# A change to a kernel

A Trainium2 kernel in raw Bass. Each change is traced through the code before it is run; then its result is given, and at the end why.

## The inputs

From the reference program:

~~~python
D_MODEL = 1024
BATCH = 1
SEQ = 512
DEPTH = 1
CHUNK = 64
N_META = 16
Q_BLOCK = 128
HEAD_DIM = 64
N_HEADS_FOX = 8
N_HEADS_SB = 8
WIDTH_FOX = N_HEADS_FOX * HEAD_DIM
WIDTH_SB = N_HEADS_SB * HEAD_DIM
D_FF = 2816
CONV_WIDTH = 3
EPS = 1e-6
SPLIT_SIZES = (WIDTH_FOX, WIDTH_FOX, WIDTH_FOX, N_HEADS_FOX,
               WIDTH_SB, WIDTH_SB, WIDTH_SB, D_MODEL, D_MODEL)
PROJ_WIDTH = sum(SPLIT_SIZES)
SPLIT_POINTS = tuple(sum(SPLIT_SIZES[:i + 1]) for i in range(len(SPLIT_SIZES) - 1))
PLE_DIM = 256
GLA_HEADS = 4
GLA_DK = 128
GLA_DV = 256
GLA_LOWRANK = 16
GLA_TAU = 16.0
GLA_CHUNK = 64
DSA_HEADS = 8
DSA_LATENT = 128
IDX_HEADS = 8
IDX_DIM = 64
TOPK_MAX = 256
REL_BUCKETS = 32
REL_MAX_DIST = 128
IN_SIZES = (
    GLA_HEADS * GLA_DK,
    GLA_HEADS * GLA_DK,
    GLA_HEADS * GLA_DV,
    GLA_HEADS * GLA_DV,
    GLA_LOWRANK,
    DSA_HEADS * DSA_LATENT,
    DSA_LATENT,
    IDX_HEADS * IDX_DIM,
    IDX_DIM,
    IDX_HEADS,
    2 * D_MODEL,
)
def setup_inputs(seed=0):
    out = dict(first_inputs(seed))
    for name, value in second_inputs(seed + 1).items():
        if name != "x":
            out[name + "_2"] = value
    return out
def setup_inputs(seed=0):
    import zlib
    import numpy as np
    out = dict(_drawn_inputs(seed))
    spreads = {}
    factors = {'conv_b': 3.174,
     'ffn1_norm_2': 4.269,
     'mix_norm_2': 2.676,
     'gla_alpha_b_2': 7.122,
     'gla_out_norm_2': 6.235,
     'ckv_norm_2': 8.0,
     'ffn2_norm_2': 5.075,
     'ple_norm_2': 8.0}
    for name, (base, spread) in spreads.items():
        noise = np.random.default_rng([zlib.crc32(name.encode()), seed]).standard_normal(out[name].shape)
        drawn = base * np.exp(spread * noise) if base else spread * noise
        out[name] = __import__('jax').numpy.asarray(drawn.astype(out[name].dtype))
    for name, factor in factors.items():
        out[name] = (out[name] * factor).astype(out[name].dtype)
    return out
~~~

## The kernel

This version passes the check below. Parts that the changes do not touch are left out, as marked.

~~~python
import math
from contextlib import ExitStack
import numpy as np
import concourse.bass as bass
from concourse import mybir
F32 = mybir.dt.float32
F32R = mybir.dt.float32r
I32 = mybir.dt.int32
ALU = mybir.AluOpType
ACT = mybir.ActivationFunctionType
AX = mybir.AxisListType
P = 128
D = 1024
KC = D // P
META = 16
SEQ = 512
T1 = SEQ + META
SKIP = META - 2
TAIL = slice(T1 - 32, T1)
OLD = P - META
TN = T1 - SKIP
HALF = 256
XROW = 576
BANK = 512
FF = 2816
FC = FF // P
EPS = 1e-6
NEG = -1e30
UT = 16
# ... lines 30 to 35 left out
U_WOUT = U_O + 4
U_UP = U_WOUT + 4
U_DOWN = U_UP + FC
U_END1 = U_DOWN + FC // 2
U_PLEP = U_END1
U_F1I = U_PLEP + 1
U_F1O = U_F1I + FC
U_GQK = U_F1O + FC // 2
U_GV = U_GQK + 4
# ... lines 45 to 55 left out
U_PLEG = U_F2O + FC // 2
U_END = U_PLEG + 4
(G_PRE, G_MIX, G_FFN, G_POST, G_F1, G_MIX2, G_GLA, G_F2, G_PLE, G_FIN) = range(0, 80, 8)
# ... lines 59 to 63 left out
C_N = C_BF + 1
class Count:
    def __init__(self, eng, sem):
        self.eng, self.sem, self.n, self.turn = eng, sem, 0, 0
    def up(self, ins):
        ins.then_inc(self.sem, 1)
        self.n += 1
        return self.n
    def wait(self, value=None):
        self.eng.wait_ge(self.sem, self.turn + (self.n if value is None else value))
    def enter(self, turns_done, per_turn):
        self.first, self.per = self.n, per_turn
# ... lines 76 to 82 left out
    both = [np.stack(cut[i:i + 2]) for i in range(0, len(cut), 2)]
# ... lines 84 to 102 left out
def layout(v):
# ... lines 104 to 137 left out
    ident, masks, gmask, onehot = shape_constants()
# ... lines 139 to 144 left out
def build(nc, wstream, h0, fw, cvec, alpha_w, rel_bias, p2, ident_c, masks_c, gmask_c, onehot_c, out):
    n_units = wstream.shape[0]
    with ExitStack() as ctx:
        signals = {}
        def sig(name):
            if name not in signals:
                signals[name] = ctx.enter_context(nc.semaphore(name))
            return signals[name]
# ... lines 153 to 159 left out
        raw = [at(f"raw{b}", [P, UT * P]) for b in range(2)]
        whi = [at(f"whi{b}", [P, UT * P], F32R) for b in range(2)]
        wlo = [at(f"wlo{b}", [P, UT * P], F32R) for b in range(2)]
        h = at("h", [P, KC, T1])
        x_at = place["at"]
        xhi, xlo = (at(name, [P, KC, XROW], F32R)[:, :, 0:T1] for name in ("xhi", "xlo"))
# ... lines 166 to 168 left out
        ident = at("ident", [P, P])
        masks_at = place["at"]
        masks = at("masks", [P, 3 * P + META])
        cv = at("cv", [P, C_N])
        per = at("per", [P, 48])
        small = per[:, 42:45]
# ... lines 175 to 181 left out
        madds = masks_r[:, P:2 * P]
        ntri_r = at("ntri_r", [P, P], F32R, offset=temp + 14720)
        neg_r = at("neg_r", [P, 8], F32R, offset=temp + 14720 + 4 * P)[:, 0:1]
        assert 14720 + 4 * P + 32 <= room
# ... lines 186 to 191 stand in the diff
        def chunks1(b, n=2):
            return regions[:, 2 * b:2 * b + n, LO:LO + TN]
        def bank(i, n=1):
            return ps[:, i * BANK:(i + n) * BANK]
# ... lines 196 to 238 left out
        mix1 = at("mix1", [P, KC, TN], offset=arena)
        yt = [at(f"yt{i}", [P, TN], offset=temp + 4 * T1 * i) for i in range(4)]
        mix = at("mix", [P, KC, SEQ], offset=x_at)
        x2hi = at("x2hi", [P, KC, SEQ], F32R, offset=x_at)
        x2lo = at("x2lo", [P, KC, SEQ], F32R, offset=x_at + 4 * KC * SEQ)
        sq = [at(f"sq{i}", [P, T1], offset=temp + 4 * T1 * i) for i in range(2)]
        nt = [at(f"nt{i}", [P, T1], offset=temp + 4 * T1 * (2 + i)) for i in range(3)]
        root = [at(f"root{i}", [P, T1], offset=temp + 4 * T1 * (5 + i)) for i in range(2)]
        sq_sum = at("sq_sum", [P, SEQ], offset=x_spare)
        root_m = at("root_m", [P, SEQ], offset=x_spare + 2048)
        sq_sum1 = at("sq_sum1", [P, TN], offset=arena + 81920)
# ... lines 250 to 258 left out
        up = at("up", [P, 2, TN], offset=temp + 4096)
        fold1 = at("fold1", [P, TN], offset=temp + 12672)
        first_up = at("first_up", [P, 4, TN], offset=arena + 4 * FC * SEQ + 24576)
        sqa1 = at("sqa1", [P, KC, TN], offset=arena + 4 * FC * SEQ + 4096)
# ... lines 263 to 336 left out
        def late_of(m, kind):
            late = bank(m % 3)[:, 0:4 * P // 2]
# ... lines 339 to 421 left out
        def o_region(m, side):
            return ((0, 1), (3, 2))[m % 2][side]
        def gr_bank(c):
            return bank((3, 2, 7, 6)[c] if c < 4 else 7)
# ... lines 426 to 433 stand in the diff
            return bank(2 * (i % 2), 2)
        def glao_at(q):
            return (2, 3, 0, 2)[q]
        GR_IN_STEP = (1, 3, 3, 3, 3, 3, 2, 2, 2, 1, 1, 0, 0, 1, 1, 2, 2, 1, 1, 0, 0, 0, 1, 1, 1, 2, 2, 1, 0, 0, 0,
# ... lines 438 to 455 left out
        def norm_places(n):
            T, at_ = NORMS[n]
            if T == TN:
                scale = regions[:, at_, LO:LO + TN]
                return scale, [slice(0, HALF), slice(HALF, TN)]
            return bank(at_), [slice(0, SEQ)]
        up0, f1, f2 = U_UP % 2, U_F1I % 2, U_F2I % 2
        NORMS = [(T1, 2), (TN, 2 * up0), (TN, 2 * (1 - up0)), (SEQ, 2 * (1 - f1)), (SEQ, 2 * (1 - f1) + 1),
                 (SEQ, 6), (SEQ, 2 * (1 - f2) + 1), (SEQ, 6)]
# ... lines 465 to 470 stand in the diff
            return sum(6 if e in LAST_BY_PE else 7 for e in range(1, n))
        def hview(k):
            return h[:, k, META:T1]
        block = ctx.enter_context(nc.Block())
        @block.sync
        def _(sp):
            sp.dma_start(cv[:], cvec).then_inc(sig("gains_in"), 16)
            for q in range(4):
                sp.dma_start(h[:, 2 * q:2 * q + 2, :], h0[:, 2 * q:2 * q + 2, :]).then_inc(sig(f"h_in{q}"), 16)
            sp.dma_start(raw[1][:], wstream[1]).then_inc(sig("raw_ready1"), 16)
            with sp.Fori(1, n_units // 2) as i:
                for b in range(2):
                    sp.wait_ge(sig("lo_done"), i * 2 + (b - 1))
                    sp.dma_start(raw[b][:], wstream[bass.ds(i * 2 + b, 1)].rearrange("u p n -> (u p) n")
                                 ).then_inc(sig(f"raw_ready{b}"), 16)
            if n_units % 2:
                sp.wait_ge(sig("lo_done"), n_units - 2)
                sp.dma_start(raw[0][:], wstream[n_units - 1]).then_inc(sig("raw_ready0"), 16)
            for j, half in [(j + e, half) for j in (0, 2) for half in range(2) for e in range(2)]:
                cols = slice(half * BANK, (half + 1) * BANK)
                sp.wait_ge(sig("out_odd" if j % 2 else "out_even"), 2 * (j // 2) + half + 1)
                sp.dma_start(out[0, j * P:(j + 1) * P, cols], outb[j][:, cols]).then_inc(sig("stored"), 16)
            sp.wait_ge(sig("stored"), 128)
        @block.gpsimd
        def _(pool):
            def low_part(b, q, w=BANK):
                cols = slice(q * w, (q + 1) * w)
                return nc.gpsimd.tensor_tensor(wlo[b][:, cols], raw[b][:, cols], whi[b][:, cols].bitcast(F32),
                                               ALU.subtract)
            for q in range(4):
                if q < 3:
                    pool.wait_ge(sig("hi_first"), q + 1)
                    low_part(0, q).then_inc(sig("lo_first"), 1)
                else:
                    pool.wait_ge(sig("hi_done"), 1)
                    low_part(0, q).then_inc(sig("lo_done"), 1)
            pool.wait_ge(sig("hi_done"), 2)
            for q in range(3):
                low_part(1, q)
            low_part(1, 3).then_inc(sig("lo_done"), 1)
# ... lines 511 to 519 stand in the diff
                    if q == 3:
                        ins.then_inc(sig("lo_done"), 1)
                    elif u in QUARTERED:
                        ins.then_inc(sig("lo_first"), 1)
            def low_pairs(first, last):
                with pool.Fori(first, last) as i:
                    for b in range(2):
                        pool.wait_ge(sig("hi_done"), i * 2 + (b + 1))
                        for q in range(3):
                            low_part(b, q)
                        low_part(b, 3).then_inc(sig("lo_done"), 1)
            pair0 = 1
            for i in sorted({u // 2 for u in PIECE}):
                if pair0 < i:
                    low_pairs(pair0, i)
# ... lines 535 to 540 stand in the diff
                low_pairs(pair0, n_units // 2)
            low_parts(n_units - 1, PIECE[n_units - 1])
        @block.scalar
        def _(act):
            step = Count(act, sig("act_step"))
            norms, roots = [1], [1]
            def weights_hi(b, pair, first=False):
                act.wait_ge(sig(f"raw_ready{b}"), pair * 16 + 16 * b)
                if not first:
                    act.wait_ge(sig("unit_done"), pair * 2 + (b - 1))
                nc.scalar.copy(whi[b][:], raw[b][:]).then_inc(sig("hi_done"), 1)
            def hi_of(u):
                if u < n_units:
                    weights_hi(u % 2, u // 2, u < 2)
            def hi_quarter(u, q):
                b, cols = u % 2, slice(q * BANK, (q + 1) * BANK)
                if q == 0:
                    act.wait_ge(sig(f"raw_ready{b}"), u // 2 * 16 + 16 * b)
                    act.wait_ge(sig("unit_done"), u - 1)
# ... lines 560 to 565 stand in the diff
                y = root[n % 2][:, 0:total.shape[-1]]
                nc.scalar.activation(y, total, ACT.Ln, bias=eps_col, scale=share).then_inc(sig("log_done"), 1)
                act.wait_ge(sig("log_done"), n + 1)
                nc.scalar.activation(y, y, ACT.Exp, scale=-0.5).then_inc(sig("root_done"), 1)
            def squares(view, T, wait_source, late):
                n = norms[0]
                norms[0] += 1
                nc.scalar.preload_act_table_set("natural_log_exp_and_others")
                for k in range(KC):
                    wait_source(k)
                    dst = sq[k % 2][:, 0:T] if k else sum_place(T)
# ... lines 577 to 583 stand in the diff
            def split_x(turn, x, T, next_weights):
                for k in range(KC):
                    act.wait_ge(sig("nt_ready"), turn * KC + k + 1)
                    nc.scalar.copy(x[:, k, 0:T], nt[k % 3][:, 0:T]).then_inc(sig("xhi_ready"), 1)
                    if k == 1:
                        hi_of(next_weights)
            def raw_x(gain, source, before, chunks=range(KC), view=hview, xh=x2hi, squared=sqa):
                for k in chunks:
                    act.wait_ge(sig(source), before(k))
                    nc.scalar.activation(xh[:, k, 0:view(k).shape[-1]], view(k), ACT.Copy,
                                         scale=cv[:, gain + k:gain + k + 1]).then_inc(sig("xhi_ready"), 1)
                    nc.scalar.activation(squared[:, k, :], view(k), ACT.Square).then_inc(sig("sq_done"), 1)
            def folded_root(n):
                norms[0] += 1
                act.wait_ge(sig("total_done"), n + 1)
                rsqrt_of(norm_places(n)[0], 1.0 / D)
            for q in range(4):
                act.dma_start(raw[0][:, q * BANK:(q + 1) * BANK], wstream[0][:, q * BANK:(q + 1) * BANK]
                              ).then_inc(sig(f"part_in{q}"), 16)
            act.dma_start(fw0[:], fw).then_inc(sig("fw_in"), 16)
            act.dma_start(ident[:], ident_c).then_inc(sig("ident_in"), 16)
            act.dma_start(masks[:], masks_c).then_inc(sig("masks_in"), 16)
            act.wait_ge(sig("gains_in"), 16)
            for q in range(4):
                act.wait_ge(sig(f"part_in{q}"), 16)
                cols = slice(q * BANK, (q + 1) * BANK)
                nc.scalar.copy(whi[0][:, cols], raw[0][:, cols]).then_inc(sig("hi_first" if q < 3 else "hi_done"), 1)
                act.wait_ge(sig(f"h_in{q}"), 16)
                for k in (2 * q, 2 * q + 1):
                    nc.scalar.activation(xhi[:, k, :], h[:, k, :], ACT.Copy, scale=cv[:, G_PRE + k:G_PRE + k + 1]
                                         ).then_inc(sig("xhi_ready"), 1)
            hi_of(1)
            nc.scalar.preload_act_table_set("natural_log_exp_and_others")
            for k in range(KC):
                nc.scalar.activation(sq0[:, k, :], h[:, k, :], ACT.Square).then_inc(sig("sq_done"), 1)
# ... lines 619 to 624 left out
            nc.scalar.copy(ident_r[:], ident[:]).then_inc(sig("exact_r"), 1)
# ... lines 626 to 715 left out
            for n in range(SB_STEPS):
# ... lines 717 to 719 left out
                if n < NS:
                    for x in range(2 if n else 1):
# ... lines 722 to 725 left out
                        nc.scalar.activation(logs, logs, ACT.Ln, bias=one_col).then_inc(sig("sb_l"), 1)
# ... lines 727 to 748 left out
                for u in units_of(FOX_STEPS + n - 1):
                    if u < U_O - 1:
                        hi_of(u + 2)
            stick_hi(NS - 1)
            hi_of(U_O + 1)
            for m in range(8):
                if m % 2 == 1:
                    hi_of(U_O + m // 2 + 2)
                if m == 0:
                    act.wait_ge(sig("evac"), D_END)
                for c in (m, 8 + m):
                    used = gates[:, c, SKIP:T1]
# ... lines 761 to 763 left out
            for u in range(U_WOUT, U_UP - 1):
                hi_of(u + 2)
            def mixed(k):
                if k < 7:
# ... lines 768 to 775 stand in the diff
                act.wait_ge(sig("gate_ready"), i + (done + 1))
                if not first:
                    act.wait_ge(sig("prod"), i + done)
                return func(i)
            def conv_gate(i):
                nc.scalar.activation(cg[:], cg[:], ACT.Gelu_apprx_tanh).then_inc(sig("gate_act"), 1)
            def hidden_hi(i, unit0, done):
                b = (unit0 + 1) % 2
# ... lines 784 to 790 stand in the diff
                hi_of(U_UP + (4, 6, 7)[i])
                act.wait_ge(sig("gate_ready"), i + 1)
                if i:
                    act.wait_ge(sig("prod"), i)
                conv_gate(i)
                if i == 0:
                    hi_of(U_UP + 5)
                act.wait_ge(sig("prod"), i + 1)
                nc.scalar.copy(hhi[:, 2 * i:2 * i + 2, :], cvl[:]).then_inc(sig("hid_hi"), 1)
            with act.Fori(3, FC // 2) as i:
                hidden_act(i, False, U_UP, 0, conv_gate)
                hidden_hi(i, U_UP, 0)
            act.wait_ge(sig("unit_done"), U_DOWN)
            act.dma_start(pin[:], p2).then_inc(sig("p_in"), 16)
            for u in range(U_DOWN, U_END1 - 1):
                hi_of(u + 2)
# ... lines 807 to 809 left out
            def ple_chunk(m):
                if m < KC - 1:
                    act.wait_ge(sig("ple_done"), m + 1)
                else:
                    act.wait_ge(sig("unit_done"), U_PLEP + 1)
                nc.scalar.copy(ple_out[:, m, :], bank(PLE_BANKS[m])).then_inc(sig("pg_evac"), 1)
            def hi_after_ple(q):
                u, cols = U_F1I + 1, slice(q * BANK, (q + 1) * BANK)
                if q == 0:
                    act.wait_ge(sig(f"raw_ready{u % 2}"), u // 2 * 16 + 16 * (u % 2))
                if q < 3:
                    act.wait_ge(sig("ple_done"), 2 * q + 2)
                else:
                    act.wait_ge(sig("unit_done"), U_PLEP + 1)
                nc.scalar.copy(whi[u % 2][:, cols], raw[u % 2][:, cols]
                               ).then_inc(sig("hi_first" if q < 3 else "hi_done"), 1)
            def store_ple(i):
                act.dma_start(ple_rows.ap()[:, 2 * i:2 * i + 2, :], ple_out[:, 2 * i:2 * i + 2, :]
                              ).then_inc(sig("p_in"), 16)
            def put_down(k):
                if k < 7:
# ... lines 831 to 837 stand in the diff
                        ple_chunk(m)
                    hi_after_ple(0)
                    hi_after_ple(1)
                elif k == 1:
                    ple_chunk(4)
                    ple_chunk(5)
                elif k == 2:
# ... lines 845 to 848 left out
                raw_x(G_F1, "res_ready", lambda k: KC + k + 1, chunks=(k,))
            act.wait_ge(sig("pg_evac"), KC)
            store_ple(0)
            def swiglu(unit0, layer, n):
# ... lines 853 to 855 left out
                hi_of(unit0 + 2)
# ... lines 857 to 922 left out
            for q in range(NG + 4):
                if q < NG:
# ... lines 925 to 927 left out
                    if kind == 8:
# ... lines 929 to 935 left out
                        nc.scalar.activation(kx[:, 3:6, :].rearrange("p j c -> p (j c)"), nbt[:, hd, P:], ACT.Exp,
                                             scale=-1.0).then_inc(sig("g_e"), 1)
# ... lines 938 to 1124 left out
            for j in (1, 3):
                for half in range(2):
                    cols = slice(half * BANK, (half + 1) * BANK)
                    act.wait_ge(sig("out_turned"), 4 * half + j + 1)
                    nc.scalar.activation(outb[j][:, cols], out_banks(j)[:, cols], ACT.Copy,
                                         scale=root[13 % 2][:, j:j + 1]).then_inc(sig("out_odd"), 1)
        @block.vector
        def _(dve):
            step = Count(dve, sig("dve_step"))
            norms, roots = [1], [1]
            vec = nc.vector
            def add_square(n, k):
                T, _ = NORMS[n]
# ... lines 1138 to 1142 left out
            def refined(total, share, done=None):
                n = roots[0]
                roots[0] += 1
                T = total.shape[-1]
# ... lines 1147 to 1163 left out
            def norm():
                total, _ = norm_places(norms[0])
                norms[0] += 1
                return refined(total, 1.0 / D)
            def raw_low(gain, k, base, view=hview, xh=x2hi, xl=x2lo):
                T = view(k).shape[-1]
                dve.wait_ge(sig("xhi_ready"), base + k + 1)
                vec.scalar_tensor_tensor(out=xl[:, k, 0:T], in0=view(k), scalar=cv[:, gain + k:gain + k + 1],
                                         in1=xh[:, k, 0:T].bitcast(F32), op0=ALU.mult, op1=ALU.subtract
                                         ).then_inc(sig("x_ready"), 1)
            def folded_sums(n):
                done = adds_before(n)
                squared = squares_of(n)
                for k in range(1, KC):
                    dve.wait_ge(sig("sq_done"), 8 * n + k + 1)
                    if k >= 2:
                        dve.wait_ge(sig("sq_added"), done + k - 1)
                    vec.tensor_tensor(squared[:, 0, :], squared[:, 0, :], squared[:, k, :], ALU.add
                                      ).then_inc(sig("sq_added"), 1)
            def folded_norm(n, to):
                y = norm()
                vec.tensor_copy(to[:], y).then_inc(sig("fold_ready"), 1)
                dve.wait_ge(sig("fold_ready"), FOLDED.index(n) + 1)
            def by_fold(dst, src):
                scale = fold[:].rearrange("p (a n) -> p a n", a=1).to_broadcast([P, 2, SEQ])
                return vec.tensor_tensor(dst, pair(src), scale, ALU.mult)
            def make_x(view, gain, T, base, xh, xl, scale, other):
                for k in range(KC + 1):
                    if k == 2:
                        other()
                    if k < KC:
                        if k >= 3:
                            dve.wait_ge(sig("x_ready"), base + k - 2)
                        vec.scalar_tensor_tensor(out=nt[k % 3][:, 0:T], in0=view(k),
                                                 scalar=cv[:, gain + k:gain + k + 1], in1=scale[:],
                                                 op0=ALU.mult, op1=ALU.mult).then_inc(sig("nt_ready"), 1)
                    if k >= 1:
                        dve.wait_ge(sig("xhi_ready"), base + k)
                        vec.tensor_tensor(xl[:, k - 1, 0:T], nt[(k - 1) % 3][:, 0:T],
                                          xh[:, k - 1, 0:T].bitcast(F32), ALU.subtract
                                          ).then_inc(sig("x_ready"), 1)
            def add_normed(gain, T, first_token, base, mix, low):
                scale = norm()
                for k in range(KC):
                    if k >= 3:
                        dve.wait_ge(sig("res_ready"), base + k - 2)
                    step.up(vec.scalar_tensor_tensor(out=nt[k % 3][:, 0:T], in0=mix[:, k, 0:T],
                                                     scalar=cv[:, gain + k:gain + k + 1], in1=scale,
                                                     op0=ALU.mult, op1=ALU.mult))
                    if k >= 1:
                        low(k - 1)
                    step.wait()
                    hk = h[:, k, first_token:first_token + T]
                    vec.tensor_tensor(hk, hk, nt[k % 3][:, 0:T], ALU.add).then_inc(sig("res_ready"), 1)
# ... lines 1218 to 1223 stand in the diff
                dve.wait_ge(sig("xhi_ready"), k + 1)
                vec.scalar_tensor_tensor(out=xlo[:, k, :], in0=h[:, k, :], scalar=cv[:, G_PRE + k:G_PRE + k + 1],
                                         in1=xhi[:, k, :].bitcast(F32), op0=ALU.mult, op1=ALU.subtract
                                         ).then_inc(sig("x_ready"), 1)
            for k in range(1, KC):
                dve.wait_ge(sig("sq_done"), k + 1)
                if k >= 2:
                    dve.wait_ge(sig("sq_first"), k - 1)
                vec.tensor_tensor(sq0[:, 0, :], sq0[:, 0, :], sq0[:, k, :], ALU.add).then_inc(sig("sq_first"), 1)
            dve.wait_ge(sig("fw_hi"), 1)
            vec.tensor_tensor(fwl[:], fw0[:, 0:KC * 8], fwh[:].bitcast(F32), ALU.subtract).then_inc(sig("fw_lo"), 1)
            gains = cv[:, G_PRE:G_PRE + KC].rearrange("p (k a) -> p k a", a=1).to_broadcast([P, KC, 32])
            step.up(vec.tensor_tensor(x_tail[:], h[:, :, TAIL], gains, ALU.mult))
            dve.wait_ge(sig("log_done"), 1)
            step.up(vec.tensor_scalar(one_m[:], regions[:, 3, LO:LO + T1], -0.5 / D, -0.5 * EPS, ALU.mult, ALU.add))
            dve.wait_ge(sig("root_done"), 1)
            step.up(vec.tensor_tensor(one_a[:], rt[:], rt[:], ALU.mult))
            step.wait()
            step.up(vec.tensor_tensor(one_a[:], one_a[:], one_m[:], ALU.mult))
            step.wait()
            vec.scalar_tensor_tensor(out=rt[:], in0=one_a[:], scalar=1.5, in1=rt[:], op0=ALU.add, op1=ALU.mult
# ... lines 1245 to 1258 left out
            def fox_lo(m):
# ... lines 1260 to 1265 left out
                else:
                    head, i = FOX[m]
                    c, cols = head // 2, slice(i * P, (i + 1) * P)
# ... lines 1269 to 1382 left out
            for n in range(SB_STEPS):
# ... lines 1384 to 1409 left out
                if 0 < n < NS:
# ... lines 1411 to 1417 left out
                    for x in range(2):
# ... lines 1419 to 1424 left out
                        if i == 3:
                            step.up(ins)
                            step.wait()
# ... lines 1428 to 1438 left out
            for m in range(8):
# ... lines 1440 to 1446 left out
                ya, yb = (regions[:, o_region(m, side), LO:LO + TN] for side in range(2))
                t0, t1 = yt[2 * (m % 2)], yt[2 * (m % 2) + 1]
                step.up(vec.tensor_tensor(t0[:], ya, gates[:, m, SKIP:T1], ALU.mult))
                vec.tensor_tensor(t1[:], yb, gates[:, 8 + m, SKIP:T1], ALU.mult).then_inc(sig("y_evac"), 1)
                dve.wait_ge(sig("y_evac"), m + 1)
                vec.tensor_tensor(t0[:], t0[:], t1[:], ALU.add).then_inc(sig("y_sum"), 1)
# ... lines 1453 to 1455 left out
            for j in range(3):
                u = U_WOUT + j
                dve.wait_ge(sig("unit_done"), u + 1)
                vec.tensor_copy(mix1[:, 2 * j:2 * j + 2, :], chunks1(u % 2)).then_inc(sig("mix_ready"), 1)
            for k in range(1, 6):
                add_square(1, k)
            dve.wait_ge(sig("mix_half"), 1)
            vec.tensor_copy(mix1[:, 6, :], regions[:, 2, LO:LO + TN]).then_inc(sig("mix_ready"), 1)
            add_square(1, 6)
            dve.wait_ge(sig("sq_done"), 16)
# ... lines 1466 to 1472 stand in the diff
                vec.tensor_copy(first_up[:, 2 * q:2 * q + 2, :], chunks1(q)).then_inc(sig("raw_out"), 1)
            folded_norm(2, fold1)
            every = fold1[:].rearrange("p (a n) -> p a n", a=1)
            two_rows = every.to_broadcast([P, 2, TN])
# ... lines 1477 to 1481 left out
            def take_gate(i):
                dve.wait_ge(sig("unit_done"), i * 2 + (U_UP + 1))
                vec.tensor_tensor(up[:], chunks1(U_UP % 2), two_rows, ALU.mult).then_inc(sig("up_gate"), 1)
            def conv(dst, up, i, col, done):
                for tap in range(3):
                    for c in range(2):
                        src = up[:, c, tap:tap + SEQ]
                        wcol = cv[:, bass.ds(i * 2 + (C_CW + 2 * FC * tap + col + c), 1)]
                        if tap == 0:
                            bcol = cv[:, bass.ds(i * 2 + (C_CB + col + c), 1)]
                            ins = vec.tensor_scalar(dst[:, c, :], src, wcol, bcol, ALU.mult, ALU.add)
                        else:
                            step.wait(step.n - 1)
# ... lines 1495 to 1500 left out
            def take_value(i, to):
                dve.wait_ge(sig("unit_done"), i * 2 + (U_UP + 2))
                vec.tensor_tensor(to, chunks1(1 - U_UP % 2), two_rows, ALU.mult).then_inc(sig("up_value"), 1)
# ... lines 1504 to 1610 left out
            def gqk_out(c):
                u, dst, scale = U_GQK + c, gqk[:, 2 * c:2 * c + 2, :], float(np.float32(P ** -0.5))
# ... lines 1613 to 1676 left out
            for q in range(NG + 2):
# ... lines 1678 to 1698 left out
                if 0 <= m < NG:
# ... lines 1700 to 1703 left out
                    if 0 < kind < 8:
# ... lines 1705 to 1707 left out
                        if m == 1:
                            scale = refined(bank(4), 1.0 / P)
# ... lines 1710 to 1746 left out
            for k in range(9):
                if k < 8:
                    if k % 2 == 0:
                        scale = refined(bank(4 + k // 2), 1.0 / 256)
# ... lines 1751 to 1905 left out
        def _(pe):
# ... lines 1907 to 1915 left out
            def places_of(b, c, T):
                if T == TN:
                    r = regions[:, 2 * b + c, :]
                    return [(r[:, LO:BANK], slice(0, HALF)), (r[:, BANK:LO + TN], slice(HALF, TN))]
                return [(bank(2 * b + c), slice(0, SEQ))]
            def low_ready(u, q):
                if q < 3:
                    pe.wait_ge(sig("lo_first"), 3 * QUARTERED.index(u) + q + 1)
                else:
                    pe.wait_ge(sig("lo_done"), u + 1)
# ... lines 1926 to 1940 left out
            def norm():
                n = norms[0]
                norms[0] += 1
                T, _ = NORMS[n]
                total, parts = norm_places(n)
                pe.wait_ge(sig("sq_added"), adds_before(n + 1))
                src = sum_place(T) if n not in FOLDED else squares_of(n)[:, 0, :]
                for tok in parts:
                    ins = mm(total[:, tok], one_col.to_broadcast([P, P]), src[:, tok], start=True,
                             stop=n not in LAST_BY_PE, skip_group_check=True)
                if n in LAST_BY_PE:
                    pe.wait_ge(sig("sq_done"), 8 * n + KC)
                    for tok in parts:
                        ins = mm(total[:, tok], one_col.to_broadcast([P, P]), sq[1][:, tok], start=False, stop=True,
                                 skip_group_check=True)
                ins.then_inc(sig("total_done"), 1)
# ... lines 1957 to 1962 left out
            def v_tile(u0, j, k, banks):
                w = (u0 + k // 4) % 2
                cols, tok = slice((k % 4) * BANK, (k % 4 + 1) * BANK), v_tokens(j)
# ... lines 1966 to 2003 left out
            for k in range(KC):
                cols = slice(8 * k, 8 * k + 8)
# ... lines 2006 to 2012 left out
            for j in range(4):
                mm(bank(6)[:, j:j + 1], rt[0:1, v_tokens(j)], one_col[0:1], start=(j == 0), stop=False,
                   skip_group_check=True)
# ... lines 2016 to 2075 left out
            for n in range(FOX_STEPS):
                if n == 0:
# ... lines 2078 to 2081 left out
                    mm(fox_scores(0, 0)[:, SEQ:T1], nident_r[:], madd_tail[:], start=False, stop=True,
                       skip_group_check=True).then_inc(sig("fox_s"), 1)
                elif n < NF:
# ... lines 2085 to 2090 left out
                    for x in range(2):
                        mm(fox_scores(n, x)[:, i * P:], nident_r[:], madd, start=False, stop=True,
                           skip_group_check=True).then_inc(sig("fox_s"), 1)
# ... lines 2094 to 2137 left out
            for n in range(SB_STEPS):
                if n < NS:
# ... lines 2140 to 2144 left out
                    if SBI[n] is None:
                        z = ps[:, 4 * BANK:4 * BANK + T1]
                        for a, e in ((0, SEQ), (SEQ, T1)):
                            for c in range(4):
                                mm(z[group(c), a:e], qz[:, c, :], qkb[:, 4 + c, a:e], start=True, stop=(e == SEQ),
                                   skip_group_check=True)
                        mm(z[:, SEQ:T1], ident_r[:], madds_tail[:], start=False, stop=True, skip_group_check=True
                           ).then_inc(sig("sb_z"), 1)
                    else:
                        for q, (head, i, _) in enumerate(SBI[n]):
                            col = 0 if q == 0 else BANK - P * (i + 1)
                            c = head // 2
                            for b in range(i + 1):
                                for x in range(2):
                                    mm(zs[x][:, col + b * P:col + (b + 1) * P],
                                       qkb[rows_of(x), 4 + c, b * P:(b + 1) * P],
                                       qkb[rows_of(x), c, i * P:(i + 1) * P], start=(q == 0 and b == 0), stop=False,
                                       skip_group_check=True)
# ... lines 2163 to 2175 left out
                elif m > 0:
                    w, subs, tw = sb_width(m), SBI[m], P
                    for x in range(2):
# ... lines 2179 to 2182 left out
                        for q, (head, i, _) in enumerate(subs):
                            col = 0 if q == 0 else BANK - P * (i + 1)
                            if has_sums(m) and i >= 2:
# ... lines 2186 to 2188 left out
                                for sp_ in parts:
                                    ins = mm(acc_[:, col + (i - 1) * P:col + i * P], neg_r.to_broadcast([P, P]),
                                             sp_[:, col + i * P:col + (i + 1) * P], start=False, stop=False,
                                             skip_group_check=True)
# ... lines 2193 to 2205 left out
                if m >= 0:
# ... lines 2207 to 2211 left out
                    else:
                        for q, (head, i, _) in enumerate(SBI[m]):
                            col = 0 if q == 0 else BANK - P * (i + 1)
                            for b in range(i + 1):
                                for x in range(2):
                                    vc = slice(64 * (head + x), 64 * (head + x) + 64)
                                    ins = mm(dst[rows_of(x), P * q:P * q + P], vb[:, b, vc],
                                             sb_a[x][:, col + b * P:col + (b + 1) * P], start=(b == 0), stop=(b == i),
                                             skip_group_check=True)
# ... lines 2221 to 2223 left out
            for m in range(8):
                if m >= 2:
                    if m % 2 == 0:
                        pe.wait_ge(sig("lo_done"), U_O + m // 2 + 1)
# ... lines 2228 to 2230 left out
            for j in range(4):
                u = U_WOUT + j
                pe.wait_ge(sig("lo_done"), u + 1)
# ... lines 2234 to 2237 left out
                if j == 0:
                    unit(u % 2, TN, yhi, ylo, 0, x_sig="y_lo")
                elif j < 3:
                    unit(u % 2, TN, yhi, ylo)
                else:
                    for c in range(2):
                        for k in range(KC):
                            ins = tile_products(u % 2, 2 * k + c, places_of(u % 2, c, TN), lambda tok: yhi[:, k, tok],
# ... lines 2246 to 2253 stand in the diff
                if waits:
                    pe.wait_ge(sig("up_value" if q else "up_gate"), i - 1)
                unit(b, TN, xhi, xlo)
            def raw_pair(unit0, x_base, order, T, xh, xl, to):
                b, seen = unit0 % 2, set()
                for q, k in order:
                    if unit0 + q in QUARTERED:
                        if k % 2 == 0:
                            low_ready(unit0 + q, k // 2)
                    elif ("unit", q) not in seen:
                        pe.wait_ge(sig("lo_done"), unit0 + q + 1)
                    if k not in seen:
                        pe.wait_ge(sig("x_ready"), x_base + k + 1)
                    seen |= {("unit", q), k}
                    for c in range(2):
                        ins = tile_products((b + q) % 2, 2 * k + c, places_of(to + q, c, T), lambda tok: xh[:, k, tok],
                                            lambda tok: xl[:, k, tok], k == 0, k == KC - 1)
                    if k == KC - 1:
                        ins.then_inc(sig("unit_done"), 1)
            def down(unit0, layer):
# ... lines 2274 to 2294 left out
                pe.wait_ge(sig("lo_done"), unit0 + 1)
                two(b0, 0, True, False).then_inc(sig("unit_done"), 1)
                with pe.Fori(0, (FC // 2 - 2) // 2) as i:
                    for b in range(2):
                        pe.wait_ge(sig("lo_done"), i * 2 + (unit0 + 2 + b))
                        two((b0 + 1 + b) % 2, i * 2 + (1 + b), False, False).then_inc(sig("unit_done"), 1)
                rest = FC // 2 - 1 - 2 * ((FC // 2 - 2) // 2)
                for q in range(rest):
                    j = FC // 2 - rest + q
                    if q == rest - 1:
                        pe.wait_ge(sig("hid_lo"), pairs)
                    pe.wait_ge(sig("lo_done"), unit0 + j + 1)
                    two((unit0 + j) % 2, j, False, j == FC // 2 - 1).then_inc(sig("unit_done"), 1)
            def hid_row(t, row, tok):
# ... lines 2309 to 2321 stand in the diff
                    ins = tile_products(0, 2 * k + c, places_of(0, c, TN), lambda tok: xhi[:, k, tok],
                                        lambda tok: xlo[:, k, tok], k == 0, k == KC - 1)
            ins.then_inc(sig("unit_done"), 1)
            pe.wait_ge(sig("fold_ready"), 1)
# ... lines 2326 to 2331 left out
            for m in range(KC):
                if m % 2 == 0:
                    low_ready(U_PLEP, m // 2)
                if m == 1:
                    pe.wait_ge(sig("down_evac"), 4)
                    norm()
# ... lines 2338 to 2346 left out
            def swiglu(unit0, layer, order):
                done, b = layer * (FC // 2), unit0 % 2
                def units_of_pair(i, after):
                    first = None if after or unit0 + 2 not in QUARTERED else unit0 + 2
                    if first is None:
                        pe.wait_ge(sig("lo_done"), i * 2 + (unit0 + 1))
# ... lines 2353 to 2355 left out
                    pe.wait_ge(sig("lo_done"), i * 2 + (unit0 + 2))
                    if after:
                        pe.wait_ge(sig("val_ready"), i + done)
                    else:
                        pe.wait_ge(sig("fold_ready"), FOLDED.index(2 + 2 * layer) + 1)
# ... lines 2361 to 2398 left out
            for u in range(U_GV, U_SPC):
                half, first = (u - U_GV) // 2, (u - U_GV) % 2 == 0
# ... lines 2401 to 2404 left out
                for j in range(4):
                    for k in range(4):
                        tok, cols = slice(j * P, (j + 1) * P), slice(k * BANK, (k + 1) * BANK)
                        for p_, (xx, ww) in enumerate(((x2hi, whi), (x2lo, whi), (x2hi, wlo))):
                            ins = mm(gv_bank(half, j), xx[:, k if first else k + 4, tok], ww[u % 2][:, cols],
                                     start=(first and k == 0 and p_ == 0), stop=(not first and k == 3 and p_ == 2),
                                     skip_group_check=True)
# ... lines 2412 to 2489 left out
            for q in range(1, NG + 4):
# ... lines 2491 to 2507 left out
                if 0 <= m < NG:
# ... lines 2509 to 2511 left out
                    if kind < 8:
                        if m >= 3 and (seen := diag_seen(m - 3)):
                            pe.wait_ge(sig("g_cp"), seen)
                        for j in range(4):
                            tile = slice(j * P, (j + 1) * P)
                            if kind >= 6:
                                size = 2 ** (kind - 1)
                                for e in range(P >> kind):
                                    at_ = j * P + 2 * size * e
                                    rows = slice(2 * size * e, 2 * size * e + size)
                                    ins = mm(late_of(m, kind)[rows, j, e], gf[m % 3][:, at_:at_ + size],
                                             gf[m % 3][:, at_ + size:at_ + 2 * size], start=True, stop=True,
                                             skip_group_check=True)
# ... lines 2525 to 2685 left out
    late = r - (P - META)
# ... lines 2687 to 2698 left out
    return np.eye(P, dtype=np.float32), masks.astype(np.float32), packed, onehot
# ... lines 2700 to 2718 left out
~~~

## The check

Each version is built for the chip and then run in the instruction-level simulator with its race detector on. The run must end, and the outputs must be finite and agree with the reference within bounds. A version can fail by a data race, a semaphore race, a deadlock, NaN or inf, wrong values, a read of memory that it has not written, or a refusal by the build. The simulator fills memory that was never written with NaN and refuses most reads of bytes that still belong to an earlier tile. The race detector takes semaphore waits and drains, with what follows from them, as order. Queue order serves between TensorE's matmuls and transposes, except in the row-tile case below; on another engine it does not order a compute instruction's write after an earlier compute instruction's read, whatever the distance. It also counts as data races, when nothing orders them, two engines on one PSUM bank and 32-partition quadrant, reads included; two matmuls from different row tiles of one tiling mode into one bank and quadrant; and two Pool instructions in which different Q7 cores both read or both write the same 16 partitions, the cores being counted from each operand's start partition. A wait on an engine's compute instruction covers its earlier compute instructions. Most reads of SBUF or PSUM bytes last written under another tensor's name are refused, padding included.

## Change 1, to the kernel above

~~~diff
--- before.py
+++ after.py
@@ -186,6 +186,7 @@
         one_col = small[:, 0:1]
         neg_col = small[:, 1:2]
         eps_col = small[:, 2:3]
+        half_col = per[:, 45:46]
         ps = ctx.enter_context(nc.psum_tensor("ps", [P, 8 * BANK], F32))
         regions = ps[:].rearrange("p (r c) -> p r c", c=2 * BANK)
         LO = BANK - HALF
@@ -426,8 +427,9 @@
         def gv_bank(half, j):
             return bank(4 * (1 - half) + j)
         PIECE = {u: P for u in (U_UP, U_UP + 1, U_PLEP, U_F1I, U_F1I + 1, U_GR + 2, U_GR + 3, U_MG1, U_DSAO + 1)}
-        QUARTERED = [0, U_PLEP, U_F1I, U_F1I + 1, U_F1I + 2, U_PLEG + 3]
-        PIECE[U_F1I + 2] = BANK
+        QUARTERED = [0, U_UP + 1, U_UP + 2, U_PLEP, U_F1I, U_F1I + 1, U_F1I + 2, U_PLEG + 3]
+        PIECE[U_F1I + 2] = PIECE[U_UP + 2] = BANK
+        HI_FIRST = [0, U_UP + 1, U_UP + 2, U_F1I + 1]
         PIECE[U_PLEG + 3] = P
         PIECE.update({u: 2 * P for u in (U_GQK + 2, U_MG1 + 3, U_GLAO, U_PLEG + 2)})
         def mg1_banks(i):
@@ -465,6 +467,10 @@
         LAST_BY_PE = [1, 3]
         FOLDED = [2, 4, 5, 6, 7]
         RAW = {4: 2 * KC, 5: 3 * KC, 6: 5 * KC, 7: 6 * KC}
+        MIX_BLOCKS = [0, P, 2 * P, 3 * P, TN - P]
+        mix_sums = regions[:, 0, LO:LO + 5]
+        mix_scale = regions[:, 2, LO:LO + TN]
+        mix_mean, mix_root = per[:, 0:5], per[:, 8:13]
         def squares_of(n):
             return {2: sqa1, 5: sqa2}.get(n, sqa)
         def adds_before(n):
@@ -511,9 +517,9 @@
             def low_parts(u, w):
                 n = BANK // w
                 for q in range(4):
-                    if u == U_F1I + 1 and q < 3:
-                        pool.wait_ge(sig("hi_first"), 3 + q + 1)
-                    elif q == 0 or u == U_F1I + 1:
+                    if u in HI_FIRST and q < 3:
+                        pool.wait_ge(sig("hi_first"), 3 * HI_FIRST.index(u) + q + 1)
+                    elif q == 0 or u in HI_FIRST:
                         pool.wait_ge(sig("hi_done"), u + 1)
                     for e in range(n):
                         ins = low_part(u % 2, q * n + e, w)
@@ -535,6 +541,9 @@
                 if 2 * i == n_units - 1:
                     break
                 for u in (2 * i, 2 * i + 1):
+                    if u == U_UP + 1:
+                        pool.wait_ge(sig("norm_mean"), 1)
+                        nc.gpsimd.tensor_tensor(mix_root, mix_mean, half_col.to_broadcast([P, 5]), ALU.pow).then_inc(sig("norm_root"), 1)
                     low_parts(u, PIECE.get(u, BANK))
                 pair0 = i + 1
             if pair0 < n_units // 2:
@@ -560,6 +569,12 @@
                 ins = nc.scalar.copy(whi[b][:, cols], raw[b][:, cols])
                 if q == 3:
                     ins.then_inc(sig("hi_done"), 1)
+            def hi_piece(u, q):
+                b, cols = u % 2, slice(q * BANK, (q + 1) * BANK)
+                if q == 0:
+                    act.wait_ge(sig(f"raw_ready{b}"), u // 2 * 16 + 16 * b)
+                    act.wait_ge(sig("unit_done"), u - 1)
+                nc.scalar.copy(whi[b][:, cols], raw[b][:, cols]).then_inc(sig("hi_first" if q < 3 else "hi_done"), 1)
             def rsqrt_of(total, share):
                 n = roots[0]
                 roots[0] += 1
@@ -577,7 +592,9 @@
                     if k >= 3:
                         act.wait_ge(sig("sq_added"), adds_before(n) + k - 2)
                     nc.scalar.activation(dst, view(k), ACT.Square).then_inc(sig("sq_done"), 1)
-                hi_of(late)
+                late()
+                if n == 1:
+                    return
                 act.wait_ge(sig("total_done"), n + 1)
                 total, _ = norm_places(n)
                 rsqrt_of(total, 1.0 / D)
@@ -768,8 +785,20 @@
                     act.wait_ge(sig("mix_ready"), k // 2 + 1)
                 else:
                     act.wait_ge(sig("unit_done"), U_WOUT + 4)
-            squares(lambda k: mix1[:, k, :] if k < 7 else regions[:, 3, LO:LO + TN], TN, mixed, U_UP + 1)
-            raw_x(G_FFN, "res_ready", lambda k: k + 1, view=lambda k: h[:, k, SKIP:T1], xh=xhi, squared=sqa1)
+            squares(lambda k: mix1[:, k, :] if k < 7 else regions[:, 3, LO:LO + TN], TN, mixed,
+                    lambda: [hi_piece(U_UP + 1, q) for q in range(4)])
+            act.wait_ge(sig("log_done"), roots[0] + 1)
+            nc.scalar.copy(root[roots[0] % 2][:, 0:TN], mix_scale).then_inc(sig("root_done"), 1)
+            roots[0] += 1
+            gain0 = cv[:, G_FFN:G_FFN + 1]
+            act.wait_ge(sig("norm_mean"), 2)
+            nc.scalar.activation(xhi[:, 0, 0:HALF], h[:, 0, SKIP:SKIP + HALF], ACT.Copy, scale=gain0
+                                 ).then_inc(sig("norm_root"), 1)
+            act.wait_ge(sig("res_ready"), 1)
+            nc.scalar.activation(xhi[:, 0, HALF:TN], h[:, 0, SKIP + HALF:T1], ACT.Copy, scale=gain0
+                                 ).then_inc(sig("xhi_ready"), 1)
+            nc.scalar.activation(sqa1[:, 0, :], h[:, 0, SKIP:T1], ACT.Square).then_inc(sig("sq_done"), 1)
+            raw_x(G_FFN, "res_ready", lambda k: k + 1, range(1, KC), lambda k: h[:, k, SKIP:T1], xhi, sqa1)
             def hidden_act(i, first, unit0, done, func):
                 b = unit0 % 2
                 weights_hi(b, i + ((unit0 - b) // 2 + 1))
@@ -784,7 +813,8 @@
                 weights_hi(b, i + ((unit0 + 1 - b) // 2 + 1))
                 act.wait_ge(sig("prod"), i + (done + 1))
                 nc.scalar.copy(hhi[:, bass.ds(i * 2, 2), :], cvl[:]).then_inc(sig("hid_hi"), 1)
-            hi_of(U_UP + 2)
+            for q in range(4):
+                hi_piece(U_UP + 2, q)
             folded_root(2)
             hi_of(U_UP + 3)
             for i in range(3):
@@ -831,7 +861,7 @@
                     act.wait_ge(sig("down_evac"), k + 1)
                 else:
                     act.wait_ge(sig("unit_done"), U_END1)
-            squares(lambda k: mix[:, k, :] if k < 7 else bank(7), SEQ, put_down, U_END1 + 1)
+            squares(lambda k: mix[:, k, :] if k < 7 else bank(7), SEQ, put_down, lambda: hi_of(U_END1 + 1))
             for k in range(KC):
                 if k == 0:
                     for m in range(4):
@@ -1218,6 +1248,7 @@
                 low(KC - 1)
             step.up(vec.memset(small[:, 0:1], 1.0))
             step.up(vec.memset(small[:, 1:2], -1.0))
+            step.up(vec.memset(half_col, -0.5))
             vec.memset(small[:, 2:3], EPS).then_inc(sig("cols_ready"), 1)
             dve.wait_ge(sig("gains_in"), 16)
             for k in range(KC):
@@ -1466,7 +1497,32 @@
             vec.tensor_copy(mix1[:, 7, :], regions[:, 3, LO:LO + TN]).then_inc(sig("mix_ready"), 1)
             dve.wait_ge(sig("mix_ready"), 5)
             whole = lambda k: h[:, k, SKIP:T1]
-            add_normed(G_MIX, TN, SKIP, 0, mix1, lambda k: raw_low(G_FFN, k, KC, whole, xhi, xlo))
+            def scaled_mix(k, a, z, scale):
+                return vec.scalar_tensor_tensor(out=nt[k % 3][:, a:z], in0=mix1[:, k, a:z],
+                                                scalar=cv[:, G_MIX + k:G_MIX + k + 1], in1=scale[:, a:z],
+                                                op0=ALU.mult, op1=ALU.mult)
+            def to_residual(k, a, z):
+                hk = h[:, k, SKIP + a:SKIP + z]
+                return vec.tensor_tensor(hk, hk, nt[k % 3][:, a:z], ALU.add)
+            dve.wait_ge(sig("total_done"), 2)
+            vec.tensor_scalar(mix_mean, mix_sums, 1.0 / D, EPS, ALU.mult, ALU.add).then_inc(sig("norm_mean"), 1)
+            norms[0] += 1
+            dve.wait_ge(sig("log_done"), roots[0] + 1)
+            for a, z, ready in ((0, HALF, "norm_mean"), (HALF, TN, "res_ready")):
+                step.up(scaled_mix(0, a, z, mix_scale))
+                step.wait()
+                to_residual(0, a, z).then_inc(sig(ready), 1)
+            dve.wait_ge(sig("root_done"), roots[0] + 1)
+            scale = root[roots[0] % 2]
+            roots[0] += 1
+            for k in range(1, KC):
+                if k >= 3:
+                    dve.wait_ge(sig("res_ready"), k - 2)
+                step.up(scaled_mix(k, 0, TN, scale))
+                raw_low(G_FFN, k - 1, KC, whole, xhi, xlo)
+                step.wait()
+                to_residual(k, 0, TN).then_inc(sig("res_ready"), 1)
+            raw_low(G_FFN, KC - 1, KC, whole, xhi, xlo)
             folded_sums(2)
             for q in range(2):
                 dve.wait_ge(sig("unit_done"), U_UP + q + 1)
@@ -2246,8 +2302,22 @@
                                                 lambda tok: ylo[:, k, tok], k == 0, k == KC - 1)
                         ins.then_inc(sig("unit_done" if c else "mix_half"), 1)
             pe.wait_ge(sig("mix_ready"), 3)
-            norm()
+            pe.wait_ge(sig("sq_added"), adds_before(2))
+            for src, first in ((sq_sum1, True), (sq[1], False)):
+                if not first:
+                    pe.wait_ge(sig("sq_done"), 2 * KC)
+                for j, t in enumerate(MIX_BLOCKS):
+                    ins = mm(mix_sums[:, j:j + 1], src[:, t:t + P], one_col, start=first and j == 0,
+                             stop=not first and j == 4, skip_group_check=True)
+            ins.then_inc(sig("total_done"), 1)
+            norms[0] += 1
             pe.wait_ge(sig("mix_ready"), 5)
+            pe.wait_ge(sig("norm_root"), 1)
+            for j in range(5):
+                n = P if j < 4 else TN - 4 * P
+                ins = mm(mix_scale[:, j * P:j * P + n], mix_root[:, j:j + 1].to_broadcast([P, P]), ident[:, P - n:],
+                         start=True, stop=True, skip_group_check=True)
+            ins.then_inc(sig("log_done"), 1)
             def up_unit(i, q, waits):
                 b = q
                 pe.wait_ge(sig("lo_done"), i * 2 + (U_UP + q + 1))
@@ -2309,13 +2379,38 @@
                 if isinstance(row, int):
                     return t[:, row, tok]
                 return t[:, bass.ds(row, 1), tok].rearrange("p a n -> p (a n)")
-            late_second = [(0, 0), (0, 1), (1, 0), (0, 2), (1, 1), (0, 3), (0, 4), (1, 2), (0, 5), (0, 6), (0, 7)]
-            late_second += [(1, k) for k in range(3, KC)]
-            raw_pair(U_UP, KC, late_second, TN, xhi, xlo, 0)
-            pe.wait_ge(sig("lo_done"), U_UP + 3)
+            def first_high(q, half):
+                for c in range(2):
+                    dst, tok = places_of(q, c, TN)[half]
+                    mm(dst, whi[(U_UP + q) % 2][:, c * P:(c + 1) * P], xhi[:, 0, tok], start=True, stop=False,
+                       skip_group_check=True)
+            def first_low(q):
+                for c in range(2):
+                    for w, xx in ((whi, xlo), (wlo, xhi)):
+                        for dst, tok in places_of(q, c, TN):
+                            mm(dst, w[(U_UP + q) % 2][:, c * P:(c + 1) * P], xx[:, 0, tok], start=False, stop=False,
+                               skip_group_check=True)
+            pe.wait_ge(sig("lo_done"), U_UP + 1)
+            pe.wait_ge(sig("norm_root"), 2)
+            first_high(0, 0)
+            pe.wait_ge(sig("xhi_ready"), KC + 1)
+            first_high(0, 1)
+            pe.wait_ge(sig("hi_first"), 3 * HI_FIRST.index(U_UP + 1) + 1)
+            pe.wait_ge(sig("root_done"), 2)
+            first_high(1, 0)
+            first_high(1, 1)
+            pe.wait_ge(sig("x_ready"), KC + 1)
+            first_low(0)
+            low_ready(U_UP + 1, 0)
+            first_low(1)
+            in_turn = [(0, 1), (1, 1), (0, 2), (1, 2), (0, 3), (0, 4), (1, 3), (0, 5), (0, 6), (1, 4), (0, 7)]
+            in_turn += [(1, k) for k in range(5, KC)]
+            raw_pair(U_UP, KC, in_turn, TN, xhi, xlo, 0)
             pe.wait_ge(sig("raw_out"), 1)
             for c in range(2):
                 for k in range(KC):
+                    if c == 0 and k % 2 == 0:
+                        low_ready(U_UP + 2, k // 2)
                     if (c, k) == (0, 2):
                         pe.wait_ge(sig("raw_out"), 2)
                         norm()
~~~

### Trace

1. Hunks, in order.
- `half_col = per[:, 45:46]`, a new column beside `small`, 42 to 44.
- `QUARTERED`, `PIECE` and `HI_FIRST` gain U_UP+1 and U_UP+2.
- `mix_sums` is five columns of region 0, `mix_scale` is 514 columns of region 2; `mix_mean`, `mix_root` are in `per`.
- `low_parts` uses `HI_FIRST.index`.
- Pool gets a `pow` on `mix_mean`, waits `norm_mean`, signals `norm_root`.
- ACT gets `hi_piece`; `squares` takes a callable and returns early for n == 1.
- ACT copies `mix_scale` into `root`, counts `root_done`, and makes xhi chunk 0 in two halves.
- U_UP+2 is split in quarters; the other `squares` call becomes a lambda.
- DVE memsets `half_col`, then has a hand-written residual loop.
- PE sums per token, spreads the root through `ident`, counts `log_done`.
- PE `first_high`, `first_low`, `in_turn`, and `low_ready` for U_UP+2.

2. Geometry of the new sums. TN = 528 - 14 = 514, so `MIX_BLOCKS` = 0, 128, 256, 384, 386. Each matmul has `src[:, t:t+P]` stationary and `one_col` moving, so partition p of column j gets the sum for token t+p. LO = 256, so the columns are 256 to 260 of bank 0. The first has `start=True` and clears the bits; j = 1 to 4 find clear bits and overwrite; the second source accumulates on all five. The values are right.

3. Geometry of the scale. For j = 0 to 3, n = 128 and `ident[:, 0:]` gives root[p] at column j*128+p. For j = 4, n = 2, `ident[:, 126:]` picks partitions 126 and 127, tokens 386+126 = 512 and 513. In region 2 the writes are 256..383, 384..511, 512..639, 640..767, 768..769; none crosses column 512. They lie in banks 4 and 5, each `start=True` on its own columns with nothing to accumulate. The values are right.

4. Does the PE overwrite live PSUM? Units of U_WOUT alternate chunks: j = 2 uses regions 0 and 1, and j = 3 uses 2 and 3, as `mix1[:, 6, :]` from region 2 shows. Sums wait `mix_ready` 3, after the j = 2 evacuation. The scale waits `mix_ready` 5, after both last copies. Closed by those waits.

5. Counting the chain. DVE waits `total_done` 2, reads bank 0, increments `norm_mean` to 1. Pool waits 1 and raises `norm_root` to 1. PE waits it, writes the scale, and raises `log_done` to 2 (roots[0] is 1 on both engines, matching PE's `root_done` wait of 2). DVE later raises `norm_mean` to 2; ACT waits 2, then raises `norm_root` to 2. The two sources of `norm_root` are ordered through this chain. PE's `log_done` increment comes well after ACT's first, and ACT's next Ln comes after it has waited for 2. No semaphore ambiguity appears here.

6. Is Pool's operand legal? `mix_mean`, `half_col` and `mix_root` are all SBUF, partitions 0 to 127, so each core keeps its own partitions and no PSUM is touched. `half_col` is memset before `cols_ready` on DVE, and the wait for `norm_mean` covers earlier DVE instructions. The Trainium skill does not say whether `pow` is accepted there. Other users of `per` columns are left out.

7. Quarter counters. ACT raises `hi_first` 3 times for unit 0, 3 for U_UP+1, 3 for U_UP+2, 3 for U_F1I+1. `HI_FIRST.index` gives 0, 1, 2, 3, so Pool waits 4, 5, 6, then 7, 8, 9, then 10, 11, 12. `lo_first` follows `QUARTERED` in the same order, as `u in QUARTERED` increments it. PE's `3 * HI_FIRST.index(U_UP + 1) + 1` is 4: quarter 0 of U_UP+1. Agreement.

8. Who reads `mix_scale`? Three places matter.
- ACT: `act.wait_ge(sig("log_done"), roots[0] + 1)` then `nc.scalar.copy(root[roots[0] % 2][:, 0:TN], mix_scale)`: banks 4 and 5, all partitions.
- DVE: `dve.wait_ge(sig("log_done"), roots[0] + 1)` then `scaled_mix(0, 0, 256, mix_scale)`: bank 4; then `scaled_mix(0, 256, 514, mix_scale)`: bank 5.
- PE later: `first_high(1, ...)` overwrites regions 2 and 3.

Does anything order ACT's copy against DVE's two reads? Both are released by the same increment, log_done = 2. DVE's wait for `root_done` stands after the whole two-trip loop. ACT's wait for `norm_mean` 2 stands after the copy. Between `log_done` and those points neither engine waits on anything the other makes: DVE's inner waits are `step.wait()`, its own semaphore. So ACT reading bank 4 and DVE reading bank 4 are unordered, and the same holds for bank 5. The skill's PSUM page says that ScalarE and VectorE reads of one bank and quadrant at the same time raise a collision, reads against reads included, often with wrong data. The check counts this as a data race.

The older path in the printed lines kept them apart: DVE read `regions[:, 3, LO:LO + T1]` only after `log_done`, which ACT raised on finishing its PSUM read, and ACT's Exp then read SBUF. Here `log_done` comes from PE, so that separation is gone.

9. PE's overwrite of region 2: `xhi_ready` KC+1 follows `res_ready` 1, after both DVE reads, and `root_done` 2 follows ACT's copy. Ordered.

10. The split of chunk 0: ACT reads h columns 14..269 while DVE writes 270..527, disjoint bytes. `res_ready` 1 gates the second half; `raw_low` waits `xhi_ready` KC+1, covering ACT's first half too. Fine.

11. Deadlock? Pool holds back the low part of U_UP+1 until `norm_mean` 1, which needs only sums after U_WOUT's units. PE's first use of U_UP needs `lo_done` U_UP+1, which precedes Pool's wait. ACT's `hi_piece(U_UP + 1, 0)` waits `unit_done` U_UP, reached by the last U_WOUT unit. ACT's quarters of U_UP+2 wait U_UP+1, reached once `in_turn` finishes k = 7 of q = 0, which depends on raw_x and raw_low only. No cycle.

12. Order in `in_turn`: (0,0) and (1,0) are done by hand with start on each half's first matmul; q = 1 asks `low_ready` at k = 2, 4, 6, and k = 1 lies in quarter 0. All k from 1 to 7 occur for both q. Values hold.

13. Weighing. Arithmetic, counters and progress hold. The fault is in step 8: ACT and DVE both read banks 4 and 5 after the same signal with no order between them, on every schedule. The forecast is a data race as a PSUM bank conflict, with refusal of `pow` a distant second.

Verdict before the run: it fails with a data race (chance of passing: 5 in 100).

### Result

The version failed with a data race.

~~~text
PsumBankConflict: PSUM bank conflict (core 0): Activation READ(ps) and the earlier DVE READ(ps) both use PSUM bank 4, partitions 0-31, and nothing orders them: the earlier instruction is DVE instruction #377 and engine Activation is only synchronized with DVE instructions through #376.
Prior Instruction I-3430 : DVE TensorScalarPtr wait:S[log_done]>=2 out=[dt.float32@nt0_131_set:[[528, 128], [1, 256]]] in=[dt.float32@mix1_121_set:[[4112, 128], [1, 256]], dt.float32@cv_60_set+8:[[262, 128], [1, 1]], dt.float32@ps_set+2304:[[4096, 128], [1, 256]]] op0=AluOpType.mult reverse0=False op1=AluOpType.mult reverse1=False apply_transpose=False is_tensor_scalar_addr=False is_scalar_tensor_tensor=True is_tensor_tensor_scan=False negate_second_output=False  update:S[dve_step]++1
Current Instruction I-1372 : ACT TensorCopy wait:S[log_done]>=2 out=[dt.float32@root1_135_set:[[528, 128], [1, 514]]] in=[dt.float32@ps_set+2304:[[4096, 128], [1, 514]]]  update:S[root_done]++1
~~~

## Trying a fix

Step 8 found it: DVE #377, I-3430, is `scaled_mix(0, 0, HALF, mix_scale)`; ACT I-1372 is the `root` copy. Both start at ps+2304, bank 4, on `log_done` 2. The copy needs bank order: its halves can follow `norm_mean` 2 and `res_ready` 1, keeping DVE's early start.

~~~diff
--- before.py
+++ after.py
@@ -789,5 +789,5 @@
                     lambda: [hi_piece(U_UP + 1, q) for q in range(4)])
             act.wait_ge(sig("log_done"), roots[0] + 1)
-            nc.scalar.copy(root[roots[0] % 2][:, 0:TN], mix_scale).then_inc(sig("root_done"), 1)
+            mix_y = root[roots[0] % 2]
             roots[0] += 1
             gain0 = cv[:, G_FFN:G_FFN + 1]
@@ -795,7 +795,9 @@
             nc.scalar.activation(xhi[:, 0, 0:HALF], h[:, 0, SKIP:SKIP + HALF], ACT.Copy, scale=gain0
                                  ).then_inc(sig("norm_root"), 1)
+            nc.scalar.copy(mix_y[:, 0:HALF], mix_scale[:, 0:HALF])
             act.wait_ge(sig("res_ready"), 1)
             nc.scalar.activation(xhi[:, 0, HALF:TN], h[:, 0, SKIP + HALF:T1], ACT.Copy, scale=gain0
                                  ).then_inc(sig("xhi_ready"), 1)
+            nc.scalar.copy(mix_y[:, HALF:TN], mix_scale[:, HALF:TN]).then_inc(sig("root_done"), 1)
             nc.scalar.activation(sqa1[:, 0, :], h[:, 0, SKIP:T1], ACT.Square).then_inc(sig("sq_done"), 1)
             raw_x(G_FFN, "res_ready", lambda k: k + 1, range(1, KC), lambda k: h[:, k, SKIP:T1], xhi, sqa1)
~~~

Each half of the copy reads one bank, after the DVE residual add that follows DVE's read of that bank. `root_done` still rises once, after both halves, so DVE's later reads and PE's overwrite keep their order. DVE raises `res_ready` 1 before waiting for `root_done` 2, so no cycle arises. What remains is a fault the first one hid, such as `per` columns in left-out lines or the new Pool `pow`; that weighs less than the closed conflict. Chance of passing: 85 in 100.

The patched version passed the check.

The pass confirms that waiting for `norm_mean` 2 and `res_ready` 1 separates ACT's and DVE's reads of banks 4 and 5; the patched version was not run on a chip. The patch cures the fault. It gives up ACT's copy of a bank beside DVE's first read of that bank: each half now follows a DVE residual add, though the first half, in bank 4, may still run beside DVE's read of bank 5, and `root_done` comes after the second half of chunk 0. The rest of the change stays. Neither half's wait was tested alone.

## Why change 1 failed

The rule is in the message and on the Trainium skill's PSUM page: two engines may not use one bank and quadrant at once, reads included. Before the change ACT raised `log_done` itself, on finishing its PSUM read, as step 8 notes. A wait for PE's increment orders each reader only after PE's writes.

On a chip, the skill page measures ScalarE and VectorE reads colliding with error 1004 and mostly wrong data, so overlapping reads would do harm.

The trace in hindsight. Step 8 decided it. The message confirms bank 4; its bank 5 half was not shown by a run, though the patched version separates that pair too. Step 11 is false in one clause: `in_turn` has (1, 2) and (1, 4) before (0, 7), and those ask `low_ready(U_UP + 1, 1)` and `low_ready(U_UP + 1, 2)`, so `unit_done` U_UP+1 depends on Pool's quarters of U_UP+1 too, and not on `raw_x` and `raw_low` only. Pool's quarters need `norm_mean` 1 and ACT's `hi_first`, both raised earlier, so its conclusion of no cycle stands, and the patched version ran to its end. Step 1 is loose: `PIECE` already held U_UP+1 and gains only U_UP+2, and `HI_FIRST` is a new list. The recounted values hold: scale columns 256 to 769, h columns 14 to 269 and 270 to 527, `hi_first` waits 4 to 12. Step 6's doubt about `pow` is settled for build and simulator, since the patched version keeps that instruction; a chip run is not shown. Step 6 left other users of `per` to left-out lines, and the pass shows no clash there under the check.

To carry over. When two engines use one PSUM bank and quadrant, check that something orders one use after the other, even if both only read. A wait by both on the producer's increment orders each of them after the producer, not one after the other.
